# A change to a kernel

A Trainium2 kernel in raw Bass. Each change is traced through the code before it is run; then its result is given, and at the end why.

## The inputs

From the reference program:

~~~python
D_MODEL = 1024
BATCH = 1
SEQ = 512
DEPTH = 2
N_A_LAYERS = max(1, DEPTH // 2)
N_B_LAYERS = DEPTH - N_A_LAYERS
DIFF_HEADS = 8
DIFF_QK_DIM = 64
DIFF_V_DIM = 2 * DIFF_QK_DIM
T5_BUCKETS = 32
T5_MAX_DISTANCE = 128
MLA_HEADS = 16
MLA_QK_NOPE = 128
MLA_QK_ROPE = 64
MLA_V_DIM = 128
MLA_Q_LORA = 512
MLA_KV_LORA = 256
ROPE_BASE = 10000.0
D_FF = 2816
CONV_WIDTH = 3
PLE_DIM = 256
Q_BLOCK = 128
RMS_EPS = 1e-6
NEG_INF = -1e30
POS_OFFSET_MAX = 1024
DEPTH_2 = 1
HEAD_DIM = 64
NSA_HEADS = 8
NSA_KV_HEADS = 2
NSA_GROUP = NSA_HEADS // NSA_KV_HEADS
CMP_BLOCK = 32
CMP_STRIDE = 16
CMP_HIDDEN = 256
SLC_BLOCK = 64
N_SELECT = 16
WINDOW = 512
NSA_Q_BLOCK = 64
N_BRANCH = 3
CONV_CHANNELS = 256
CONV_WIDTH_2 = 31
GLA_HEADS = 4
GLA_KEY_DIM = 128
GLA_VALUE_DIM = 256
GLA_GATE_RANK = 16
GLA_TAU = 16.0
GLA_CHUNK = 64
REL_BUCKETS = 32
REL_MAX_DIST = 128
D_FF_2 = -(-8 * D_MODEL // (3 * 256)) * 256
EPS = 1e-6
NEG = -1e30
BIG = 1e30
D_IN = sum(IN_SPLITS)
def setup_inputs(seed=0):
    out = dict(first_inputs(seed))
    for name, value in second_inputs(seed + 1).items():
        if name != "x":
            out[name + "_2"] = value
    return out
def setup_inputs(seed=0):
    import zlib
    import numpy as np
    out = dict(_drawn_inputs(seed))
    spreads = {}
    factors = {'a_lam_k1': 8.0,
     'a_lam_q2': 8.0,
     'kv_norm': 4.376,
     'ckv_norm': 4.806,
     'k_nope_norm': 8.0,
     'k_pe_norm': 8.0,
     'b_cq_norm': 8.0,
     'b_q_nope_norm': 8.0,
     'b_q_pe_norm': 8.0,
     'ffn_conv_b': 3.396,
     'ple_norm': 5.78,
     'mix_norm_g_2': 2.68,
     'cmp_pos_k_2': 8.0,
     'cmp_w1_k_2': 3.303,
     'cmp_b1_k_2': 64.0,
     'cmp_w2_k_2': 3.269,
     'cmp_pos_v_2': 15.627,
     'cmp_b1_v_2': 64.0,
     'conv_b_2': 23.45,
     'conv_ln_g_2': 22.548,
     'conv_ln_b_2': 64.0,
     'gla_b_alpha_2': 8.0,
     'gla_norm_g_2': 7.083,
     'ple_norm_g_2': 200.0,
     'ffn_norm_g_2': 8.0,
     'p_2': 3.754,
     'ple_w_gate_2': 5.343,
     'ple_w_proj_2': 3.758}
    for name, (base, spread) in spreads.items():
        noise = np.random.default_rng([zlib.crc32(name.encode()), seed]).standard_normal(out[name].shape)
        drawn = base * np.exp(spread * noise) if base else spread * noise
        out[name] = jnp.asarray(drawn.astype(out[name].dtype))
    for name, factor in factors.items():
        out[name] = (out[name] * factor).astype(out[name].dtype)
    return out
~~~

## The kernel

This version passes the check below. Parts that the changes do not touch are left out, as marked.

~~~python
import math
from collections import namedtuple
from contextlib import ExitStack
import concourse.bass as bass
import numpy as np
from concourse import mybir
P = 128
S = 512
D = 1024
DC = D // P
NQ = S // P
FF = 2816
FC = FF // P
# ... lines 14 to 16 left out
AH, AQK = 8, 64
LAM_INIT = 0.8 - 0.6 * math.exp(0.0)
BH, NOPE, ROPE = 16, 128, 64
QL, KVL = 512, 256
ROPE_BASE = 10000.0
CH, CKV, CD = 8, 2, 64
CMPB, CMPS, HID = 32, 16, 256
NCMP = S // CMPS - CMPB // CMPS + 1
CC, CW = 256, 31
GH, GK, GV, GCH, TAU = 4, 32, 64, 64, 16.0
NCH = S // GCH
SLOT, RING = 12 * P, 3
LEN = [(i + 1) * P for i in range(NQ)]
# ... lines 30 to 35 stand in the diff
ALU = mybir.AluOpType
ACT = mybir.ActivationFunctionType
AX = mybir.AxisListType
STREAM = [
    ("a_qkv", 3 * AH, (DC, DC), (1, 1)), ("a_wo", DC, (DC, DC), (1, 1)),
    ("ffn0_in", 2 * FC, (DC, DC), (1, 1)), ("ffn0_out", 2 * DC, (FC // 2, FC // 2), (1, 1)),
    ("ple0", DC, (DC + 2, DC + 2), (2, 2)),
    ("b_dkv", 3, (DC, DC), (1, 1)), ("b_dq", 4, (DC, DC), (1, 1)), ("b_pair", 2 * B_PAIRS, (12, 8), (3, 4)),
# ... lines 44 to 50 left out
GROUP, TILE, PER = {}, {}, {}
# ... lines 52 to 99 left out
def wait(eng, sem, value):
    if not (isinstance(value, int) and value <= 0):
        eng.wait_ge(sem, value)
# ... lines 103 to 119 left out
def build_program(nc, a, out):
    with ExitStack() as ctx:
# ... lines 122 to 129 left out
        def sem(name):
            return ctx.enter_context(nc.semaphore(name))
        lin = ctx.enter_context(nc.psum_tensor("lin", [P, 2, 512], F32))
        scores = ctx.enter_context(nc.psum_tensor("scores", [P, 2, 512], F32))
        stat = ctx.enter_context(nc.psum_tensor("stat", [P, 512], F32))
        turn = ctx.enter_context(nc.psum_tensor("turn", [P, 2, 512], F32))
        obank = ctx.enter_context(nc.psum_tensor("obank", [P, 512], F32))
# ... lines 137 to 163 left out
        def v1(name, j=0, n=1):
            c = VEC[name] + j
            return vec[:, c:c + n]
# ... lines 167 to 224 left out
        c_sc = area(at, NQ, 2, S); c_mix_hi = area_r("c_mix_hi", at, DC, S); c_gl = at; at += 8 * S
        c_z = area(at, 23, S); at += 23 * S
        c_ct = c_z[:, 8:16, :]
        c_hp = area(at, 2, S + CW - 1); at += 2 * (S + CW - 1)
        c_acc = area(at, 2, S); at += 2 * S
        c_bias = area(at, CH, S); at += CH * S
# ... lines 231 to 233 left out
        c_pts = (c_pt, g[:, :, :].rearrange("p (x j) s -> p x j s", x=2))
        turns = (turn, lin)
        onehot = area(at + 6 * S, S)[0:BUCKETS, :]
        relt = area(at + 7 * S, CH)[0:BUCKETS, :]; at += 8 * S
        c_v = area(at, 2, NQ, P); at += 2 * S
        c_ga = area(at, NQ, 24); at += NQ * 24
        c_kc = area(at, 32); at += 32
        c_vc = area(at, 2, CD); at += 2 * CD
# ... lines 242 to 317 left out
        def _(pe):
# ... lines 319 to 398 left out
            def turn_weights(src, i, dst_bank):
                for j in range(i + 1):
                    mm = pe.transpose(dst_bank[:, j * P:(j + 1) * P], src[:, j * P:(j + 1) * P], ident)
                return mm
# ... lines 403 to 405 left out
            def a_step(s, par, proj, attn, tail):
# ... lines 407 to 412 left out
                def score(k):
                    if attn:
# ... lines 415 to 418 left out
                        for c in range(2):
                            rows = slice(64 * c, 64 * c + 64)
# ... lines 421 to 450 left out
                if attn:
                    hd = s - 1
                    for k in range(NQ):
# ... lines 454 to 456 left out
                        turn_weights(a_sc[:, i, 0, :], i, turn[:, k % 2, :]).then_inc(q.a_turned, 1)
# ... lines 458 to 470 left out
            def down_sums(n):
                tiles, m = (((0, 1), ones), ((2,), ones64), ((3, 4, 5, 6), ones))[n]
                pe.wait_ge(q.bd_squared, tiles[-1] + 1)
                wait(pe, q.bd_logged, n)
# ... lines 475 to 489 left out
            pe.matmul(obank[:, :], rot, b_rt[:, 0, :], start=True, stop=True).then_inc(q.bd_rotated, 1)
            end_stage(pe, 5)
            def b_step(s, par, proj, attn):
# ... lines 493 to 502 left out
                def values(t, w, half):
                    pe.wait_ge(q.tile_taken, t - 1)
# ... lines 505 to 513 left out
                def score(x, k):
                    if attn:
# ... lines 516 to 519 left out
                        wait(pe, q.b_biased, n - 1)
                        qb = slice(i * P, (i + 1) * P)
                        rows = slice(64 * x, 64 * x + 64)
# ... lines 523 to 526 left out
                def turn_(x, *ks):
                    if attn:
                        for k in ks:
                            n, i = 8 * (s - 1) + 4 * x + k, NQ - 1 - k
                            pe.wait_ge(q.b_weights, n + 1)
                            wait(pe, q.b_tcopied, n - 1)
                            turn_weights(b_sc[:, x, i, :], i, turn[:, k % 2, :]).then_inc(q.b_turned, 1)
                def product(x):
                    if attn:
                        pe.wait_ge(q.b_tcopied, 8 * (s - 1) + 4 * x + 4)
                        if x == 0:
                            pe.wait_ge(q.tile_taken, TILE["b_pair"] + 7 * s)
                            wait(pe, q.b_otaken, 2 * s - 2)
# ... lines 540 to 546 left out
                def sums(j):
                    if proj:
                        pe.wait_ge(q.b_squared, 5 * s + j + 1)
                        wait(pe, q.b_logged, 5 * s + j)
# ... lines 551 to 555 left out
                if proj:
# ... lines 557 to 559 left out
                    pe.matmul(obank[:, :], rot, b_rt[:, 0, :], start=True, stop=True).then_inc(q.b_rotated, 1)
# ... lines 561 to 572 left out
            pe.matmul(scores[:, 1, :], walpha[32:48, :], c_z[32:48, 22, :], start=True, stop=True).then_inc(q.gl_alpha, 1)
# ... lines 574 to 580 left out
            for k in range(8):
# ... lines 582 to 584 left out
                pe.wait_ge(q.tile_taken, t - 1)
# ... lines 586 to 592 left out
            for x in range(2):
                for c in range(2):
                    mm = pe.matmul(obank[64 * x:64 * x + 64, 0:NCMP], w2c[:, c, :],
                                   c_hid[:, c, x * NCMP:(x + 1) * NCMP], start=c == 0, stop=c == 1)
            mm.then_inc(q.kc_made, 1)
            pe.wait_ge(q.kc_copied, 1)
            for x in range(2):
                for c in range(2):
                    mm = pe.matmul(obank[0:NCMP, x * CD:(x + 1) * CD], c_hid[:, 2 + c, x * NCMP:(x + 1) * NCMP],
                                   w2c[:, 2 + c, :], start=c == 0, stop=c == 1)
            mm.then_inc(q.kc_made, 1)
            pe.wait_ge(q.kc_copied, 3)
            end_stage(pe, 10)
            pe.wait_ge(q.gl_abs, 1)
            for kv in range(2):
                for t in range(4):
                    for i in range(NQ):
                        hd = 4 * kv + t
                        at_ = (t * NQ + i) * NCMP
# ... lines 612 to 629 stand in the diff
                wait(pe, q.cc_copied, hd - 1)
                for i in range(NQ):
                    mm = pe.transpose(turn[0:NCMP, hd % 2, i * P:(i + 1) * P], c_cs[:, hd, i, :], ident)
                mm.then_inc(q.cc_turned, 1)
            pe.wait_ge(q.cc_biased, 2)
# ... lines 635 to 646 stand in the diff
                        cc_turn(2 * k + 1)
                    if s == 1 and k == 0:
# ... lines 649 to 660 stand in the diff
                mm = pe.matmul(stat[:, :], ones, c_acc[:, x, :], start=x == 0, stop=x == 1)
            mm.then_inc(q.ln_summed, 1)
            pe.wait_ge(q.gl_prod, 3)
            for hd in range(GH):
                rows = slice(GK * hd, GK * hd + GK)
                b = (scores[:, 0, :], scores[:, 1, :], turn[:, 0, :], turn[:, 1, :])[hd]
                for n in range(NCH):
                    ch = slice(n * GCH, (n + 1) * GCH)
                    mm = pe.matmul(b[64 * (n % 2):64 * (n % 2) + 64, (n // 2) * GCH:(n // 2 + 1) * GCH],
                                   gl_kt[rows, ch], gl_qt[rows, ch], start=True, stop=True)
                mm.then_inc(q.gl_att, 1)
            for j in range(NQ):
                mm = pe.transpose(obank[:, j * P:(j + 1) * P], gl_kd[:, j * P:(j + 1) * P], ident)
            mm.then_inc(q.gl_kdt, 1)
            for x in range(2):
                for j in range(NQ):
                    mm = pe.transpose(lin[:, x, j * P:(j + 1) * P], c_z[:, 18 + x, j * P:(j + 1) * P], ident)
# ... lines 678 to 684 left out
            for n in range(NCH):
                rows = slice(64 * (n % 2), 64 * (n % 2) + 64)
# ... lines 687 to 692 left out
            for x in range(2):
                for odd in range(2):
                    rows = slice(64 * odd, 64 * odd + 64)
# ... lines 696 to 710 left out
            for x in range(2):
                pe.wait_ge(q.gl_sq, x + 1)
                pe.wait_ge(q.gl_sum, 2)
                wait(pe, q.gl_log, x)
# ... lines 715 to 724 left out
        def _(ve):
# ... lines 726 to 739 left out
            def add_square(norm, c):
                n = NORM[norm]
                ve.wait_ge(q.h_squared, DC * n + c + 1)
                wait(ve, q.squares_added, (DC - 1) * n + c - 1)
                ve.tensor_tensor(sq_sum, sq_sum, sq_last, ALU.add).then_inc(q.squares_added, 1)
# ... lines 745 to 771 left out
            def residual(name, norm, *gain):
                t, halves = TILE[name], name in ("ffn0_out", "ffn1_out", "ffn2_out", "b_wo")
                def add(i, k):
                    for u in range(1 + halves):
# ... lines 776 to 778 left out
                        if u:
                            ve.wait_ge(q.tile_taken, at_)
                        ve.tensor_tensor(h[:, 2 * i + k, :], lin[:, (t + j) % 2, :], h[:, 2 * i + k, :], ALU.add)\
                            .then_inc(q.tile_taken, 1)
                    return q.tile_taken, at_ + 1
                chunks(add, norm, *gain)
            def take(t, par, dst):
                ve.wait_ge(q.tile_done, t + 1)
                ve.tensor_tensor(dst, lin[:, par, :], r[:, :], ALU.mult).then_inc(q.tile_taken, 1)
            def bias_of_any_positions():
# ... lines 789 to 793 left out
                for i in range(NQ):
                    ve.tensor_scalar(a_dist[:, OFF[i]:OFF[i] + LEN[i]], posf[:, 0:LEN[i]], -1.0, posq[:, i:i + 1],
                                     ALU.mult, ALU.add).then_inc(q.bias_built, 1)
                    for hd in range(AH):
                        ve.tensor_scalar(a_bias[:, hd, OFF[i]:OFF[i] + LEN[i]], maskt[:, S - LEN[i]:S],
                                         a_tab[:, hd:hd + 1], None, ALU.add).then_inc(q.bias_built, 1)
                base = 2 + NQ * (1 + AH)
                with ve.Fori(0, BUCKETS - 1) as b:
# ... lines 802 to 805 left out
                    for hd in range(AH):
                        ve.scalar_tensor_tensor(out=a_bias[:, hd, :], in0=a_mask, scalar=a_diff[:, bass.ds(AH * b + AH + hd, 1)],
                                                in1=a_bias[:, hd, :], op0=ALU.mult, op1=ALU.add).then_inc(q.bias_built, 1)
# ... lines 809 to 817 left out
            def conv_ffn(n):
# ... lines 819 to 821 left out
                t0, f0 = TILE[f"ffn{n}_in"], 2 * FC * n
# ... lines 823 to 854 left out
            def ple(n, norm, *gain):
# ... lines 856 to 860 left out
                t0, g0 = TILE[f"ple{n}"], DC * n
# ... lines 862 to 929 left out
            def a_step(s, par, proj, attn, tail):
# ... lines 931 to 934 left out
                def biased(k):
                    if attn:
# ... lines 937 to 941 left out
                        for x in range(2):
                            ve.tensor_tensor_reduce(out=a_sc[:, i, x, 0:LEN[i]], in0=scores[:, x, 0:LEN[i]], in1=bias,
                                                    scale=-(AQK ** -0.5), scalar=3e38, op0=ALU.add, op1=ALU.min,
                                                    accum_out=nmax[:, 2 * i + x:2 * i + x + 1]).then_inc(q.a_biased, 1)
                def weights_(k):
                    if attn:
# ... lines 948 to 957 left out
                        ve.scalar_tensor_tensor(out=a_sc[:, i, 0, 0:LEN[i]], in0=a_sc[:, i, 1, 0:LEN[i]],
                                                scalar=d[:, 1:2], in1=a_sc[:, i, 0, 0:LEN[i]], op0=ALU.mult,
                                                op1=ALU.add).then_inc(q.a_weights, 1)
# ... lines 961 to 989 left out
                if attn:
                    ve.wait_ge(q.a_pv, s)
                    ve.tensor_copy(a_rawo, obank[:, :]).then_inc(q.a_otaken, 1)
# ... lines 993 to 1005 left out
            t0 = TILE["b_dkv"]
# ... lines 1007 to 1024 left out
            ve.tensor_tensor(b_rt[:, 1, :], obank[:, :], sinb[:, :], ALU.mult).then_inc(q.bd_terms, 1)
            ve.tensor_tensor(b_rt[:, 2, :], b_rt[:, 0, :], cosb[:, :], ALU.mult).then_inc(q.bd_terms, 1)
            ve.wait_ge(q.bd_terms, 2)
            ve.tensor_tensor(b_kp, b_rt[:, 1, :], b_rt[:, 2, :], ALU.add).then_inc(q.bd_terms, 1)
            end_stage(ve, 5)
            def b_step(s, par, proj, attn):
                def take_(j):
                    if proj:
                        ve.wait_ge(q.tile_done, TILE["b_pair"] + 7 * s + j + 1)
                        bank = lin[:, (TILE["b_pair"] + 7 * par + j) % 2, :]
                        if j < 5:
                            ve.tensor_copy(b_raw[:, j, :], bank).then_inc(q.tile_taken, 1)
                        else:
                            half = slice((j - 5) * 2 * P, (j - 4) * 2 * P)
                            ve.tensor_copy(b_v[:, par, :, half].rearrange("p x (j c) -> p j x c", c=P),
                                           bank.rearrange("p (j x c) -> p j x c", j=2, x=2)).then_inc(q.tile_taken, 1)
                def biased(x, k):
                    if attn:
                        n, i = 8 * (s - 1) + 4 * x + k, NQ - 1 - k
                        ve.wait_ge(q.b_scored, n + 1)
                        wait(ve, q.b_turned, n - 7)
# ... lines 1046 to 1066 left out
                def output(x):
                    if attn:
                        ve.wait_ge(q.b_pv, 2 * s - 1 + x)
                        ve.tensor_copy(b_o[:, 2 * (s - 1) + x, :], obank[:, :]).then_inc(q.b_otaken, 1)
# ... lines 1071 to 1074 left out
                if proj:
                    ve.wait_ge(q.b_rotated, s + 1)
                    ve.tensor_tensor(b_rt[:, 1, :], obank[:, :], sinb[:, :], ALU.mult).then_inc(q.b_terms, 1)
                    ve.tensor_tensor(b_rt[:, 2, :], b_rt[:, 0, :], cosb[:, :], ALU.mult).then_inc(q.b_terms, 1)
                    ve.wait_ge(q.b_terms, 2 * s + 2)
                    ve.tensor_tensor(b_qp[:, par, :], b_rt[:, 1, :], b_rt[:, 2, :], ALU.add).then_inc(q.b_rope, 1)
# ... lines 1081 to 1086 left out
            conv_ffn(1)
            end_stage(ve, 7)
            add_square("ple1", DC - 1)
            mix_n = rounded[0]
            ple(1, "mix2", "mix2", c_mix_hi)
            end_stage(ve, 8)
            add_square("mix2", DC - 1)
            for c in range(DC):
# ... lines 1095 to 1112 stand in the diff
                for half in range(2):
                    rows = slice(64 * half, 64 * half + 64)
                    for over in range(2):
                        pos = vec[rows, VEC["cmp_pos"] + 16 * (k // 2) + 8 * over:VEC["cmp_pos"] + 16 * (k // 2) + 8 * over + 8]
                        ins = ve.tensor_tensor(c_zp[rows, k // 2, 8 * over:8 * over + 8, (k % 2) * NCMP:(k % 2 + 1) * NCMP],
                                               z[rows, half::2, over:over + NCMP],
                                               pos.unsqueeze(2).broadcast_to([64, 8, NCMP]), ALU.add)
                        ins.then_inc(q.zp_made, 1)
            for k in range(4):
                t = TILE["c_cmp"] + 2 * k
                ve.wait_ge(q.tile_done, t + 1)
                ve.tensor_copy(c_hid[:, k, :], lin[:, t % 2, 0:2 * NCMP]).then_inc(q.tile_taken, 1)
                ve.wait_ge(q.tile_done, t + 2)
                ve.wait_ge(q.tile_taken, t + 1)
                ve.tensor_tensor(c_hid[:, k, :], lin[:, (t + 1) % 2, 0:2 * NCMP], c_hid[:, k, :], ALU.add)\
                    .then_inc(q.tile_taken, 1)
# ... lines 1129 to 1138 left out
            ve.tensor_tensor_scan(gl_b, gl_reset, gl_l, 0.0, ALU.mult, ALU.add).then_inc(q.gl_scan, 1)
# ... lines 1140 to 1146 left out
            for i in range(NQ):
                n = min(NCMP, 7 + 8 * i)
                first = S - P - P * i + CMPB - 1
                ve.tensor_copy(c_cb[:, :, i, 0:n], c_bias[:, :, first:first + CMPS * (n - 1) + 1:CMPS]).then_inc(q.cb_made, 1)
            ve.wait_ge(q.cb_made, 1 + NQ)
            ve.wait_ge(q.kc_made, 1)
            ve.tensor_copy(c_kc[:, 0:NCMP], obank[:, 0:NCMP]).then_inc(q.kc_copied, 1)
            ve.wait_ge(q.kc_made, 2)
            for x in range(2):
                ve.tensor_copy(c_vc[0:NCMP, x, :], obank[0:NCMP, x * CD:(x + 1) * CD]).then_inc(q.kc_copied, 1)
            end_stage(ve, 10)
            for kv in range(2):
                ve.wait_ge(q.cc_scored, kv + 1)
                ve.scalar_tensor_tensor(
                    out=c_cs[:, 4 * kv:4 * kv + 4, :, :].rearrange("p h i n -> p (h i n)"), in0=scores[:, kv, 0:4 * NQ * NCMP],
                    scalar=-1.0, in1=c_cb[:, 4 * kv:4 * kv + 4, :, :].rearrange("p h i n -> p (h i n)"),
# ... lines 1163 to 1167 left out
            ve.tensor_tensor(cs3, cs3, c_cmin.unsqueeze(2).broadcast_to([P, CH * NQ, NCMP]), ALU.subtract)\
                .then_inc(q.cc_reduced, 1)
            ve.wait_ge(q.cc_exped, 1)
            ve.tensor_reduce(c_cden, cs3, AX.X, ALU.add).then_inc(q.cc_reduced, 1)
            ve.wait_ge(q.cc_reduced, 3)
            ve.reciprocal(c_cden, c_cden).then_inc(q.cc_recip, 1)
            ve.wait_ge(q.cc_recip, 1)
            ve.wait_ge(q.gates_made, 1)
            d3 = c_cden.rearrange("p (h i) -> p h i", i=NQ)
            ve.tensor_tensor(d3, d3, c_ga[:, :, :].rearrange("p i (h b) -> p h i b", b=3)[:, :, :, 0], ALU.mult)\
                .then_inc(q.cc_recip, 1)
            ve.wait_ge(q.cc_recip, 2)
            ve.tensor_scalar(d3[:, :, 0], d3[:, :, 0], v1("first_block"), None, ALU.mult).then_inc(q.cc_recip, 1)
# ... lines 1181 to 1196 stand in the diff
            def weights_(n):
                s, i = n // 4, NQ - 1 - n % 4
                d = den[:, 2 * i:2 * i + 2]
# ... lines 1200 to 1206 stand in the diff
                                     ALU.mult).then_inc(q.c_weights, 1)
            for s in range(CH):
                if s in (4, 6):
                    c_output((s - 4) // 2)
                for k in range(NQ):
                    n, i = 4 * s + k, NQ - 1 - k
                    ve.wait_ge(q.c_scored, n + 1)
# ... lines 1214 to 1226 stand in the diff
            end_stage(ve, 11)
            ve.memset(gl_bds[:, :, :], 0.0).then_inc(q.gl_scale, 1)
            ve.wait_ge(q.gl_scale, 3)
            ve.wait_ge(q.ln_summed, 1)
            for x in range(2):
                ve.scalar_tensor_tensor(out=c_acc[:, x, :], in0=stat[:, :], scalar=-1.0 / CC, in1=c_acc[:, x, :],
                                        op0=ALU.mult, op1=ALU.add).then_inc(q.ln_cent, 1)
            ve.wait_ge(q.gl_exps, 4)
            ve.scalar_tensor_tensor(out=gl_qt, in0=c_z[:, 16, :], scalar=GK ** -0.5, in1=gl_t[:, 0, :], op0=ALU.mult,
                                    op1=ALU.mult).then_inc(q.gl_prod, 1)
            ve.tensor_tensor(gl_kt, c_z[:, 17, :], gl_t[:, 1, :], ALU.mult).then_inc(q.gl_prod, 1)
            ve.tensor_tensor(gl_kd, c_z[:, 17, :], gl_e[:, 1, :], ALU.mult).then_inc(q.gl_prod, 1)
            for hd in range(GH):
                b = (scores[:, 0, :], scores[:, 1, :], turn[:, 0, :], turn[:, 1, :])[hd]
# ... lines 1241 to 1244 left out
            ve.tensor_copy(gl_kdt[:, :, :].rearrange("p j c -> p (j c)"), obank[:, :]).then_inc(q.gl_kdc, 1)
# ... lines 1246 to 1253 left out
            for n in range(NCH):
                b = (scores[:, 0, :], scores[:, 1, :])[n % 2]
                ve.wait_ge(q.gl_u, n + 1)
                for hd in range(GH):
                    rows = slice(GK * hd, GK * hd + GK)
                    ve.tensor_copy(gl_us[rows, n, :], b[rows, hd * GV:(hd + 1) * GV]).then_inc(q.gl_uc, 1)
            ve.wait_ge(q.gl_uc, 4 * NCH)
            ve.memset(gl_st[:, 0, :], 0.0).then_inc(q.gl_state, 1)
            for n in range(1, NCH):
                ve.wait_ge(q.gl_state, n)
                ve.scalar_tensor_tensor(out=gl_st[:, n, :], in0=gl_st[:, n - 1, :], scalar=gl_dn[:, n - 1:n],
                                        in1=gl_us[:, n - 1, :], op0=ALU.mult, op1=ALU.add).then_inc(q.gl_state, 1)
            ve.wait_ge(q.gl_state, NCH)
            for hd in range(GH):
                rows = slice(GK * hd, GK * hd + GK)
                ve.tensor_copy(gl_bds[rows, :, hd * GV:(hd + 1) * GV], gl_st[rows, :, :]).then_inc(q.gl_bd, 1)
            for x in range(2):
                ve.wait_ge(q.gl_out, 5 + x)
                ve.tensor_copy(gl_o[:, x, :], (stat, obank)[x][:, :]).then_inc(q.gl_sum, 1)
# ... lines 1273 to 1279 left out
            for x in range(2):
# ... lines 1281 to 1284 left out
                ve.wait_ge(q.gl_silu, x + 1)
# ... lines 1286 to 1293 left out
            t0 = TILE["ffn2_in"]
            def gated(i, u):
                ve.wait_ge(q.tile_done, t0 + 2 * u + 1 + 4 * i)
                ve.tensor_tensor(f_c[:, 2 * u, :], lin[:, (t0 + 2 * u) % 2, :], r[:, :], ALU.mult)\
                    .then_inc(q.tile_taken, 1)
                ve.wait_ge(q.tile_done, t0 + 2 * u + 2 + 4 * i)
                ve.tensor_tensor(f_c[:, 2 * u + 1, :], lin[:, (t0 + 2 * u + 1) % 2, :], r[:, :], ALU.mult)\
                    .then_inc(q.tile_taken, 1)
                ve.wait_ge(q.tile_taken, t0 + 2 * u + 2 + 4 * i)
# ... lines 1303 to 1318 left out
        def _(ac):
# ... lines 1320 to 1329 left out
            def square(norm, c, sem_, value):
# ... lines 1331 to 1334 left out
                else:
                    dst = sq_last
                    wait(ac, q.squares_added, (DC - 1) * n + c - 1)
# ... lines 1338 to 1348 left out
            def factor(name):
                n = NORM[name]
                ac.wait_ge(q.h_summed, n + 1)
                ac.activation(lnr[:, :], stat[:, :], ACT.Ln, bias=eps[:, 0:1], scale=1.0 / D).then_inc(q.r_logged, 1)
                ac.wait_ge(q.r_logged, n + 1)
                ac.activation(r[:, :], lnr[:, :], ACT.Exp, scale=-0.5).then_inc(q.r_ready, 1)
            def inv_sqrt(dst, n, summed, logged, factor_, summed_v, logged_v):
                ac.wait_ge(summed, summed_v)
                ac.activation(dst, stat[:, :], ACT.Ln, bias=eps[:, 0:1], scale=1.0 / n).then_inc(logged, 1)
                ac.wait_ge(logged, logged_v)
                ac.activation(dst, dst, ACT.Exp, scale=-0.5).then_inc(factor_, 1)
            def conv_ffn(n):
                factor(f"ffn{n}")
                t0, f0 = TILE[f"ffn{n}_in"], 2 * FC * n
                def pair(i, u):
                    for j in range(2):
# ... lines 1365 to 1369 left out
                        ac.wait_ge(q.tile_taken, t0 + k + 1 + 4 * i)
                        wait(ac, q.f_through, FC * n + 2 * i + u - 1)
                        ac.activation(f_c[:, k, :], f_u[:, k, 2:S + 2], ACT.Identity, bias=vec[:, w + 3:w + 4],
                                      scale=vec[:, w + 2:w + 3]).then_inc(q.f_first, 1)
                def silu(p):
                    ac.wait_ge(q.f_conv, 2 * f0 + 4 * p + 4)
                    wait(ac, q.f_through, FC * n + p - 1)
                    ac.activation(f_sg[:, p % 2, :], f_c[:, 2 * (p % 2) + 1, :], ACT.Silu).then_inc(q.f_silu, 1)
# ... lines 1378 to 1381 left out
            def ple(n, norm, stage):
                factor(f"ple{n}")
                t0, g0 = TILE[f"ple{n}"], DC * n
                def sigmoid(i, j):
                    before(GROUP[f"ple{n}"] + j + 2 * i)
                    ac.wait_ge(q.tile_taken, t0 + 2 * j + 1 + 4 * i)
                    ac.activation(p_sg[:, j, :], p_gp[:, j, :], ACT.Sigmoid).then_inc(q.ple_sigmoid, 1)
# ... lines 1389 to 1415 left out
            def a_step(s, par, proj, attn, tail):
                hd = s - 1
                def squared(j):
                    if proj:
                        ac.wait_ge(q.tile_taken, TILE["a_qkv"] + 3 * s + j + 1)
# ... lines 1421 to 1482 left out
            for j in range(7):
                before(GROUP["b_dkv"] + j)
                ac.wait_ge(q.tile_taken, TILE["b_dkv"] + j + 1)
# ... lines 1486 to 1490 left out
            def b_step(s, par, proj, attn):
                def squared(j):
                    if proj:
                        ac.wait_ge(q.tile_taken, TILE["b_pair"] + 7 * s + j + 1)
# ... lines 1495 to 1510 left out
                def turned(x, *ks):
                    if attn:
                        for k in ks:
# ... lines 1514 to 1517 left out
                            ac.activation(b_pt[:, 0:i + 1, i * P:(i + 1) * P],
                                          turn[:, k % 2, 0:LEN[i]].rearrange("p (j c) -> p j c", c=P), ACT.Copy)\
# ... lines 1520 to 1528 left out
            b_steps(ac, b_step)
            ac.wait_ge(q.b_otaken, BH)
            out_highs(b_o, b_o_hi, (BH - 2, BH - 1))
            residual_squares("b_wo", "ffn1", 6)
            conv_ffn(1)
            residual_squares("ffn1_out", "ple1", 7)
            ac.dma_start(onehot, a["onehot"]).then_inc(q.extra_in, 16)
            ac.dma_start(relt, a["relt"]).then_inc(q.extra_in, 16)
# ... lines 1537 to 1550 stand in the diff
                .then_inc(q.gates_made, 1)
            for x in range(2):
                ac.wait_ge(q.c_vturned, x + 1)
                ac.activation(c_v[:, x, :, :].rearrange("p j c -> p (j c)"), turn[:, x, :], ACT.Copy)\
                    .then_inc(q.c_vcopied, 1)
            ac.wait_ge(q.gl_alpha, 1)
            ac.activation(gl_x, scores[:, 1, :], ACT.Identity, bias=v1("b_alpha")).then_inc(q.gl_abs, 1)
            ac.wait_ge(q.gl_abs, 1)
            ac.activation(gl_l, gl_x, ACT.Abs).then_inc(q.gl_abs, 1)
            ac.wait_ge(q.gl_abs, 2)
            ac.activation(gl_l, gl_l, ACT.Exp, scale=-1.0).then_inc(q.gl_exp, 1)
            ac.wait_ge(q.gl_exp, 1)
            ac.activation(gl_l, gl_l, ACT.Ln, bias=ones[:, 0:1]).then_inc(q.gl_ln, 1)
            for k in range(4):
                before(GROUP["c_cmp"] + 2 * k)
                before(GROUP["c_cmp"] + 2 * k + 1)
                ac.wait_ge(q.tile_taken, TILE["c_cmp"] + 2 * k + 2)
                ac.activation(c_hid[:, k, :], c_hid[:, k, :], ACT.Silu, bias=v1("cmp_b1", k)).then_inc(q.hid_act, 1)
# ... lines 1569 to 1571 left out
            ac.activation(cs3, cs3, ACT.Exp, scale=-(CD ** -0.5)).then_inc(q.cc_exped, 1)
            for s in range(CH + 1):
                for k in range(NQ):
                    i = NQ - 1 - k
                    if s < CH:
                        n = 4 * s + k
                        for x in range(2):
                            ac.wait_ge(q.c_biased, 2 * n + x + 1)
# ... lines 1580 to 1582 left out
                    if s == 0:
                        for hd in (2 * k, 2 * k + 1):
                            ac.wait_ge(q.cc_turned, hd + 1)
                            ac.activation(c_ct[0:NCMP, hd, :], turn[0:NCMP, hd % 2, :], ACT.Copy).then_inc(q.cc_copied, 1)
                    if s > 0:
                        for x in range(2):
                            ac.wait_ge(q.c_turned, 8 * (s - 1) + 2 * k + x + 1)
                            if k == 0 and x == 0:
                                wait(ac, q.c_pv, s - 2)
                            ac.activation(c_pts[(s - 1) % 2][:, x, 0:i + 1, i * P:(i + 1) * P],
                                          turns[k % 2][:, x, 0:LEN[i]].rearrange("p (j c) -> p j c", c=P), ACT.Copy)\
                                .then_inc(q.c_tcopied, 1)
# ... lines 1595 to 1598 left out
            ac.activation(gl_t[:, 1, :], gl_b, ACT.Exp, scale=-1.0).then_inc(q.gl_exps, 1)
# ... lines 1600 to 1602 left out
            for x in range(2):
                ac.wait_ge(q.ln_cent, x + 1)
                ac.activation(gl_s[:, x, :], c_acc[:, x, :], ACT.Square).then_inc(q.ln_sq, 1)
            out_highs(low, g_hi, range(NQ))
            ac.wait_ge(q.ln_summed, 2)
            ac.activation(gl_e[:, 2, :], stat[:, :], ACT.Ln, bias=eps[:, 0:1], scale=1.0 / CC).then_inc(q.ln_logged, 1)
            ac.wait_ge(q.ln_logged, 1)
            ac.activation(gl_e[:, 2, :], gl_e[:, 2, :], ACT.Exp, scale=-0.5).then_inc(q.ln_logged, 1)
# ... lines 1611 to 1622 left out
            t0 = TILE["ffn2_in"]
            def gate(i, u):
                before(GROUP["ffn2_in"] + 2 * u + 4 * i)
                ac.wait_ge(q.tile_taken, t0 + 2 * u + 1 + 4 * i)
                wait(ac, q.f_through, 2 * FC + 2 * i + u - 1)
                ac.activation(f_sg[:, u, :], f_c[:, 2 * u, :], ACT.Silu).then_inc(q.s_gate, 1)
# ... lines 1629 to 1654 left out
def _blocks(w):
    k, m = w.shape
    return w.reshape(k // P, P, m // P, P).transpose(2, 1, 0, 3).reshape(m // P, P, k)
# ... lines 1658 to 1678 left out
def _lay_out(x):
# ... lines 1680 to 1697 left out
        return np.stack([_blocks(first), _blocks(second)], axis=1).reshape(2 * FC, P, D)
    def ple(gate, proj):
        return np.concatenate([_blocks(gate), _blocks(proj)], axis=2)
# ... lines 1701 to 1710 left out
    a["w_b_dq"] = _blocks(f["b_w_dq"][0])
# ... lines 1712 to 1714 left out
    for n in range(B_PAIRS):
        up = np.concatenate([uq[:, n, 0, :NOPE], uq[:, n, 1, :NOPE], uq[:, n, 0, NOPE:], uq[:, n, 1, NOPE:]], axis=1)
        kv = np.concatenate([ukv[:, n, 0, :NOPE], ukv[:, n, 1, :NOPE], ukv[:, n, 0, NOPE:], ukv[:, n, 1, NOPE:]], axis=1)
        keys, values = _blocks(kv)[:2], kv[:, 2 * NOPE:]
        values = values.reshape(KVL // P, P, 2 * P).transpose(1, 0, 2).reshape(P, -1)
        pair += [_side_by_side(_blocks(up)), np.pad(np.concatenate([_side_by_side(keys), values], axis=1), ((0, 0), (0, 4 * P)))]
    a["w_b_pair"] = np.stack(pair)
    a["w_b_wo"] = _halves(_blocks(f["b_w_o"][0]))
    w = f["w_in_2"][0]
    splits = [512, 128, 128, 128, 128, 128, 128, 24, 512, 128, 128, 256, 16, 256]
    nq, kc, vc, ks, vs, kw, vw, ng, cu, gq, gk, gv, ga, gr = np.split(w, np.cumsum(splits)[:-1], axis=1)
    heads = [nq[:, CD * i:CD * (i + 1)] for i in range(CH)]
    cols = [c for t in range(4) for c in (heads[t], heads[t + 4])] + [ks, kw, vs, vw]
    for m in (kc, vc):
# ... lines 1729 to 1737 stand in the diff
        t = np.concatenate([f["ffn_conv_w"][n], f["ffn_conv_b"][n][None]])
        t = t.reshape(4, 2, FC, P).transpose(3, 2, 1, 0)
        return t.reshape(P, -1)
    inv = np.exp(np.float32(-math.log(ROPE_BASE)) * np.arange(ROPE // 2, dtype=np.float32) * np.float32(2.0 / ROPE))
    dw = f["conv_w_2"][0]
    vecs = {
        "attn0": _columns(f["attn_norm"][0]), "attn1": _columns(f["attn_norm"][1]), "kv": _columns(f["kv_norm"]),
        "ffn0": _columns(f["ffn_norm"][0]), "ffn1": _columns(f["ffn_norm"][1]),
# ... lines 1746 to 1751 left out
        "inv_freq": np.tile(inv, 4).reshape(P, 1), "conv0": conv(0), "conv1": conv(1),
        "cmp_b1": np.concatenate([_columns(f["cmp_b1_k_2"][0]), _columns(f["cmp_b1_v_2"][0])], axis=1),
        "cmp_pos": np.concatenate([f[n][0].reshape(16, P).T for n in ("cmp_pos_k_2", "cmp_pos_v_2")], axis=1),
        "dw": dw.reshape(CW, 2, P).transpose(2, 1, 0).reshape(P, -1), "dw_b": _columns(f["conv_b_2"][0]),
        "ln_g": _columns(f["conv_ln_g_2"][0]), "ln_b": _columns(f["conv_ln_b_2"][0]),
        "b_alpha": _columns(f["gla_b_alpha_2"][0]), "gla_g": _columns(f["gla_norm_g_2"][0]),
        "t5_start": np.tile(np.array(bucket_starts(), np.float32), (P, 1)),
# ... lines 1759 to 1776 left out
~~~

## The check

Each version is built for the chip and then run in the instruction-level simulator with its race detector on. The run must end, and the outputs must be finite and agree with the reference within bounds. A version can fail by a data race, a semaphore race, a deadlock, NaN or inf, wrong values, a read of memory that it has not written, or a refusal by the build. The simulator fills memory that was never written with NaN and refuses most reads of bytes that still belong to an earlier tile.

## Change 1, to the kernel above

~~~diff
--- before.py
+++ after.py
@@ -30,6 +30,7 @@
 OFF = [sum(LEN[:i]) for i in range(NQ)]
 CAUSAL = sum(LEN)
 B_PAIRS = BH // 2
+C_IN = [14, 15, 12, 13, 8, 9, 10, 11, 22, 6, 7, 18, 19, 16, 17, 20, 21, 4, 5, 0, 1, 2, 3]
 F32 = mybir.dt.float32
 F32R = mybir.dt.float32r
 I32 = mybir.dt.int32
@@ -612,18 +613,21 @@
                         mm = pe.matmul(scores[:, kv, at_:at_ + NCMP], c_z[64 * kv:64 * kv + 64, t, i * P:(i + 1) * P],
                                        c_kc[64 * kv:64 * kv + 64, 0:NCMP], start=True, stop=True)
                 mm.then_inc(q.cc_scored, 1)
-            def c_out_product(hd, j):
-                out_rows = slice(64 * (hd % 2), 64 * (hd % 2) + 64)
-                kv = hd // 4
+            def c_out_product(s, j):
+                t, x = s // 2, s % 2
                 if j == 0:
-                    pe.wait_ge(q.c_tcopied, 8 * hd + 8)
-                    wait(pe, q.c_otaken, hd // 2)
-                for x in range(2):
-                    pe.matmul(obank[out_rows, j * P:S], c_v[:, x, j, kv * CD:(kv + 1) * CD],
-                              c_pts[hd % 2][:, x, j, j * P:S], start=j == 0 and x == 0, stop=False)
+                    pe.wait_ge(q.c_tcopied, 8 * s + 8)
+                    if x == 0:
+                        wait(pe, q.c_otaken, t)
+                for kv in range(2):
+                    mm = pe.matmul(obank[CD * kv:CD * kv + CD, j * P:S], c_v[:, x, j, kv * CD:(kv + 1) * CD],
+                                   c_pts[x][:, kv, j, j * P:S], start=j == 0 and x == 0, stop=False)
+                if j == NQ - 1 and x == 1:
+                    for kv in range(2):
+                        mm = pe.matmul(obank[CD * kv:CD * kv + CD, :], c_vc[0:NCMP, kv, :], c_ct[0:NCMP, t + 4 * kv, :],
+                                       start=False, stop=True)
                 if j == NQ - 1:
-                    pe.matmul(obank[out_rows, :], c_vc[0:NCMP, kv, :], c_ct[0:NCMP, hd, :],
-                              start=False, stop=True).then_inc(q.c_pv, 1)
+                    mm.then_inc(q.c_pv, 1)
             def cc_turn(hd):
                 pe.wait_ge(q.cc_scaled, 1)
                 pe.wait_ge(q.c_vcopied, 2)
@@ -635,12 +639,18 @@
             for s in range(CH + 2):
                 for k in range(NQ):
                     i = NQ - 1 - k
+                    if 0 < s <= CH:
+                        n = 4 * (s - 1) + k
+                        pe.wait_ge(q.c_weights, 2 * n + 2)
+                        for x in range(2):
+                            wait(pe, q.c_tcopied, 2 * n - 3 + x)
+                            turn_weights(c_sc[:, i, x, :], i, turns[n % 2][:, x, :]).then_inc(q.c_turned, 1)
                     if s < CH:
-                        rows = slice(64 * (s // 4), 64 * (s // 4) + 64)
                         wait(pe, q.c_biased, 8 * s + 2 * k)
-                        for x in range(2):
-                            mm = pe.matmul(scores[:, x, 0:LEN[i]], c_z[rows, s % 4, i * P:(i + 1) * P],
-                                           c_z[rows, 4 + x, 0:LEN[i]], start=True, stop=True)
+                        for kv in range(2):
+                            rows = slice(64 * kv, 64 * kv + 64)
+                            mm = pe.matmul(scores[:, kv, 0:LEN[i]], c_z[rows, s // 2, i * P:(i + 1) * P],
+                                           c_z[rows, 4 + s % 2, 0:LEN[i]], start=True, stop=True)
                         mm.then_inc(q.c_scored, 1)
                     if s == 0:
                         cc_turn(2 * k)
@@ -649,12 +659,6 @@
                         pe.wait_ge(q.cc_copied, CH)
                     if s > 1:
                         c_out_product(s - 2, k)
-                    if 0 < s <= CH:
-                        n = 4 * (s - 1) + k
-                        pe.wait_ge(q.c_weights, 2 * n + 2)
-                        for x in range(2):
-                            wait(pe, q.c_tcopied, 2 * n - 3 + x)
-                            turn_weights(c_sc[:, i, x, :], i, turns[n % 2][:, x, :]).then_inc(q.c_turned, 1)
             end_stage(pe, 11)
             pe.wait_ge(q.conv_step, 2 * CW)
             for x in range(2):
@@ -1095,18 +1099,30 @@
                 remainder(c_mix_hi, g_lo, "mix2", c, mix_n, q.h_gained)
             ve.wait_ge(q.r_ready, NORM["mix2"] + 1)
             t0 = TILE["c_in"]
-            def c_take(j, jj):
+            def conv_tap(k):
+                x, j = k % 2, k // 2
+                if j == 0:
+                    ve.wait_ge(q.c_glu, 3)
+                    ve.tensor_scalar(c_acc[:, x, :], c_hp[:, x, 0:S], v1("dw", CW * x), v1("dw_b", x), ALU.mult,
+                                     ALU.add).then_inc(q.conv_step, 1)
+                elif j < CW:
+                    ve.wait_ge(q.conv_step, k - 1)
+                    ve.scalar_tensor_tensor(out=c_acc[:, x, :], in0=c_hp[:, x, j:j + S], scalar=v1("dw", CW * x + j),
+                                            in1=c_acc[:, x, :], op0=ALU.mult, op1=ALU.add).then_inc(q.conv_step, 1)
+            ve.memset(c_hp[:, :, 0:CW - 1], 0.0).then_inc(q.c_glu, 1)
+            taps = 0
+            for j, z in enumerate(C_IN):
                 ve.wait_ge(q.tile_done, t0 + j + 1)
-                ve.tensor_tensor(c_z[:, j, :], lin[:, (t0 + jj) % 2, :], r[:, :], ALU.mult).then_inc(q.tile_taken, 1)
-            for i in range(0, 11):
-                for u in range(2):
-                    c_take(2 * i + u, u)
-            c_take(22, 22)
-            ve.memset(c_hp[:, :, 0:CW - 1], 0.0).then_inc(q.c_glu, 1)
-            for x in range(2):
-                ve.wait_ge(q.c_sigmoid, x + 1)
-                ve.tensor_tensor(c_hp[:, x, CW - 1:], c_z[:, 12 + x, :], c_acc[:, x, :], ALU.mult)\
-                    .then_inc(q.c_glu, 1)
+                ve.tensor_tensor(c_z[:, z, :], lin[:, (t0 + j) % 2, :], r[:, :], ALU.mult).then_inc(q.tile_taken, 1)
+                if z in (12, 13):
+                    ve.wait_ge(q.c_sigmoid, z - 11)
+                    ve.wait_ge(q.tile_taken, t0 + j + 1)
+                    ve.tensor_tensor(c_hp[:, z - 12, CW - 1:], c_z[:, z, :], c_acc[:, z - 12, :], ALU.mult)\
+                        .then_inc(q.c_glu, 1)
+                if j >= 4:
+                    for k in range(taps, min(2 * CW, taps + 4)):
+                        conv_tap(k)
+                    taps = min(2 * CW, taps + 4)
             end_stage(ve, 9)
             for k in range(4):
                 z = c_z[:, 8 + k, :].rearrange("p (n l) -> p l n", l=CMPS)
@@ -1181,16 +1197,6 @@
             ve.wait_ge(q.cc_recip, 3)
             ve.tensor_tensor(cs3, cs3, c_cden.unsqueeze(2).broadcast_to([P, CH * NQ, NCMP]), ALU.mult)\
                 .then_inc(q.cc_scaled, 1)
-            def conv_tap(k):
-                x, j = k % 2, k // 2
-                if j == 0:
-                    ve.wait_ge(q.c_glu, 3)
-                    ve.tensor_scalar(c_acc[:, x, :], c_hp[:, x, 0:S], v1("dw", CW * x), v1("dw_b", x), ALU.mult,
-                                     ALU.add).then_inc(q.conv_step, 1)
-                elif j < CW:
-                    ve.wait_ge(q.conv_step, k - 1)
-                    ve.scalar_tensor_tensor(out=c_acc[:, x, :], in0=c_hp[:, x, j:j + S], scalar=v1("dw", CW * x + j),
-                                            in1=c_acc[:, x, :], op0=ALU.mult, op1=ALU.add).then_inc(q.conv_step, 1)
             def c_output(pair_):
                 ve.wait_ge(q.c_pv, 2 * pair_ + 2)
                 ve.tensor_copy(low[:, pair_, :], obank[:, :]).then_inc(q.c_otaken, 1)
@@ -1200,7 +1206,8 @@
                 ve.wait_ge(q.c_exped, 2 * n + 2)
                 ve.reciprocal(d, d).then_inc(q.c_recip, 1)
                 ve.wait_ge(q.c_recip, n + 1)
-                ve.tensor_tensor(d, d, c_ga[:, i, 3 * s + 1:3 * s + 3], ALU.mult).then_inc(q.c_gated, 1)
+                gate_ = c_ga[:, i, :].rearrange("p (kv t b) -> p kv t b", kv=2, b=3)[:, :, s // 2, 1 + s % 2]
+                ve.tensor_tensor(d, d, gate_, ALU.mult).then_inc(q.c_gated, 1)
                 ve.wait_ge(q.c_gated, n + 1)
                 for x in range(2):
                     ve.tensor_scalar(c_sc[:, i, x, 0:LEN[i]], c_sc[:, i, x, 0:LEN[i]], d[:, x:x + 1], None,
@@ -1214,13 +1221,11 @@
                     wait(ve, q.c_turned, 2 * n - 6)
                     for x in range(2):
                         ve.tensor_tensor_reduce(out=c_sc[:, i, x, 0:LEN[i]], in0=scores[:, x, 0:LEN[i]],
-                                                in1=c_bias[:, s, S - LEN[i]:S], scale=-(CD ** -0.5), scalar=3e38,
+                                                in1=c_bias[:, s // 2 + 4 * x, S - LEN[i]:S], scale=-(CD ** -0.5), scalar=3e38,
                                                 op0=ALU.add, op1=ALU.min,
                                                 accum_out=nmax[:, 2 * i + x:2 * i + x + 1]).then_inc(q.c_biased, 1)
                     if n:
                         weights_(n - 1)
-                    for j in range(2):
-                        conv_tap(2 * n + j)
             weights_(4 * CH - 1)
             for pair_ in (2, 3):
                 c_output(pair_)
@@ -1537,14 +1542,14 @@
             ple(1, "mix2", 8)
             load_p(2)
             factor("mix2")
-            for j in range(23):
+            for j, z in enumerate(C_IN):
                 before(GROUP["c_in"] + j)
-                if j in (14, 15):
+                if z in (14, 15):
                     ac.wait_ge(q.tile_taken, TILE["c_in"] + j + 1)
-                    ac.activation(c_acc[:, j - 14, :], c_z[:, j, :], ACT.Sigmoid).then_inc(q.c_sigmoid, 1)
-                if j in (20, 21):
+                    ac.activation(c_acc[:, z - 14, :], c_z[:, z, :], ACT.Sigmoid).then_inc(q.c_sigmoid, 1)
+                if z in (20, 21):
                     ac.wait_ge(q.tile_taken, TILE["c_in"] + j + 1)
-                    ac.activation(c_z[:, j, :], c_z[:, j, :], ACT.Silu).then_inc(q.gl_silu, 1)
+                    ac.activation(c_z[:, z, :], c_z[:, z, :], ACT.Silu).then_inc(q.gl_silu, 1)
             end_stage(ac, 9)
             ac.wait_ge(q.gates_turned, 1)
             ac.activation(c_ga[:, :, :], stat[:, :].rearrange("p (i c) -> p i c", c=P)[:, :, 0:24], ACT.Sigmoid)\
@@ -1729,9 +1734,11 @@
         for x in range(CKV):
             cols += [m[:, CD * x:CD * (x + 1)]] * 2
     cols += [cu, gq, gk, gv, gr, ng, np.zeros((D, 8), w.dtype), ga, np.zeros((D, 80), w.dtype)]
-    a["w_c_in"] = _blocks(np.concatenate(cols, axis=1))
+    a["w_c_in"] = _blocks(np.concatenate(cols, axis=1))[C_IN]
     a["w_c_cmp"] = _halves(np.concatenate([_blocks(f["cmp_w1_k_2"][0]), _blocks(f["cmp_w1_v_2"][0])]))
-    a["w_c_out"] = _blocks(f["w_out_2"][0])
+    w = f["w_out_2"][0]
+    heads = [w[CD * i:CD * (i + 1)] for i in range(CH)]
+    a["w_c_out"] = _blocks(np.concatenate([heads[t + 4 * kv] for t in range(4) for kv in range(2)] + [w[CD * CH:]]))
     def twice(v):
         return np.concatenate([v, v]).reshape(P, 1)
     def conv(n):
~~~

### Trace

1. The hunks in order.
 - `C_IN`: a 23-entry list used as a tile order.
 - PE `c_out_product`: step s now means head pair t = s//2 and branch x = s%2; touches `obank`, `c_pts`, `c_v`, `c_vc`, `c_ct`, `c_pv`, `c_otaken`.
 - PE main loop: score operands change (`scores` banks 0 and 1), and the `turn_weights` block moves from the end of the trip to its start (`turn`, `lin`, `c_weights`, `c_tcopied`, `c_turned`), with a removal hunk for the old place.
 - DVE stage 9: takes follow `C_IN`; GLU products and `conv_tap` move in (`c_z`, `c_hp`, `c_acc`, `c_glu`, `conv_step`).
 - DVE stage 11: `conv_tap` is removed; gate slice and bias index change.
 - ACT stage 9: sigmoid and silu follow `C_IN`.
 - Host: `w_c_in` permuted, `w_c_out` rows permuted.

2. Is `C_IN` a permutation? 14,15,12,13 | 8,9,10,11 | 22 | 6,7 | 18,19 | 16,17 | 20,21 | 4,5 | 0..3 gives 23 distinct values over 0..22. `_blocks(...)[C_IN]` puts block `C_IN[j]` at stream position j, and DVE writes `c_z[:, z, :]` from `lin[:, (t0 + j) % 2, :]`. The old bank was `(t0 + u) % 2` with j = 2i+u, the same parity. The PE loop that fills these tiles is left out.

3. Does the GLU get its operands? At j=0 and 1, z=14 and 15 are taken; ACT waits `tile_taken` to TILE+1 and TILE+2 and writes `c_acc[:, 0]`, `c_acc[:, 1]`. At j=2, z=12: DVE waits `c_sigmoid` 1, then `tile_taken` t0+3, then multiplies. At j=3, `c_sigmoid` 2. ACT reaches those sigmoids without needing tiles 2 and 3 from DVE, so nothing circular shows. Silu for z=20, 21 waits positions j+1 = 16 and 17, which are those takes.

4. Are all taps issued, and in order? Trips j=4..22 are 19; four taps each reach 62 on trip 16 (j=19), cut by `min(2 * CW, taps + 4)`. Tap 0 waits `c_glu` 3, counted by the memset and two GLU products, so the sigmoid values in `c_acc` have been read before they are overwritten. Tap 2 waits `conv_step` 1 and tap 61 waits 60: each follows the previous tap on the same x. PE still waits 2*CW = 62. `c_acc` now lives through stage 10; the printed allocation gives it its own 2*S after `c_hp`, before `c_bias`. Any alias would be in left-out lines and is not counted.

5. Scores. s=0: t=0, keys block 4 (ks); s=1: block 5 (kw); s=7: query block 3, block 5. Query block t holds heads t and t+4 on rows 0-63 and 64-127, and the key block holds the two kv heads on the same rows. The two matmuls use different row tiles; could they write one bank together? They write `scores[:, 0]` and `scores[:, 1]`, each 512 fp32 = 2 KiB, so separate banks. One increment on the later matmul suffices, since the Trainium skill states that MATMULs complete in program order. Bias `s // 2 + 4 * x` and gate view (kv, t, b) at `s // 2, 1 + s % 2` name the same heads and branch.

6. Output product. For t=0: s'=0 (x=0) starts at j=0 in both 64-row halves of `obank`; s'=1 continues without start and adds `c_ct` for heads 0 and 4 at j=3. The halves are different quadrants, and the Trainium skill gives the written bits per bank and quadrant, so the second start does not clear the first. `c_pv` rises once per s'. `c_output(0)` waits 2; s'=2 waits `c_otaken` 1; s'=6 waits 3, supplied after `weights_(31)` by `c_output(2)`, which needs `c_pv` 6 from s'=5 at PE s=7. It closes. `c_pts[x]` matches ACT's `c_pts[(s - 1) % 2]`, and reuse is held by `wait(ac, q.c_pv, s - 2)`. `w_c_out` rows follow the order head t, t+4.

7. Moved `turn_weights`: can it deadlock? Trip n does turn n-4 before score n. Weights n-4 come in DVE trip n-3, which needs only score n-3, already issued. `c_tcopied` for m=n-4 asks for copies through m-2 = n-6, done in ACT trip n-2. DVE trip n waits `c_turned` 2n-6, meaning turns through n-4, which PE now issues before score n. Trip n=16: turn 12, DVE wants 26 = 2*13. No cycle.

8. What else used the turn banks before the first turn? At s=0, `cc_turn(hd)` transposes into `turn[0:NCMP, hd % 2, ...]`, waiting `cc_copied, hd - 1`. The last, hd=6 and hd=7, wait 5 and 6, so only heads 0..5 are known copied. Heads 6 and 7 lie in `turn` banks 0 and 1 until ACT's `ac.activation(c_ct[0:NCMP, hd, :], turn[0:NCMP, hd % 2, :], ACT.Copy)` at s=0, k=3.
 The guard is `if s == 1 and k == 0:` followed by `pe.wait_ge(q.cc_copied, CH)`. In the old order it stood before the turn block; now the turn block stands above it in the same trip.

9. First trip after that, s=1, k=0: n = 0, i = 3. PE waits `c_weights` 2; `c_tcopied` thresholds are -3 and -2, dropped by `wait`. Then `turn_weights(c_sc[:, 3, x, :], 3, turns[0][:, x, :])` writes all 512 columns of `turn[:, 0]` and `turn[:, 1]`.
 Does `c_weights` 2 imply the copies of heads 6 and 7? It comes from `weights_(0)`, in DVE trip 1, which needs `c_exped` 2 from ACT trip 0. ACT copies heads 6 and 7 only in trip 3, after `c_biased` 8 and `cc_turned` 7 and 8. PE's score at s=0, k=3 already waited `c_biased` 6, i.e. DVE trip 2, which follows `weights_(0)` on the same queue. So the `c_weights` wait does not hold PE back at all in practice.
 Is there another chain? `c_biased` is raised by DVE; the only ACT count PE took in cc_turn that bears on these copies is `cc_copied` 6. No order exists between the ACT reads of heads 6 and 7 and the PE writes.

10. The ACT read and PE write touch the same PSUM bank and quadrants with nothing between them; the Trainium skill calls simultaneous access of that kind a bank collision. If PE goes first, the copied `c_ct` would also be wrong for heads 6 and 7. The missing order exists on every schedule, and values would go wrong only as a consequence.

11. Ranking: the unordered overwrite of `turn` at PE s=1, k=0 is the only fault found; stage 9, the gates, the bias and the output weights close. The forecast is a data race on `turn` between PE transposes of step 0 and ACT's copies of compressed-branch heads 6 and 7.

Verdict before the run: it fails with a data race (chance of passing: 4 in 100).

### Result

The version failed with a data race.

~~~text
PsumBankConflict: PSUM bank conflict (core 0): Activation READ(turn) and the earlier PE WRITE(turn) both use PSUM bank 5, partitions 0-31, and nothing orders them: the earlier instruction is PE instruction #6970 and engine Activation is only synchronized with PE instructions through #6962.
Prior Instruction I-9018 :  PE Matmult out=[dt.float32@turn_set+384:[[1024, 128], [1, 128]]] in=[dt.float32@consts_60_set+256:[[1024, 128], [1, 128]], dt.float32@arena_64_set+3456:[[29824, 128], [1, 128]]] start_tensor_calc=True stop_tensor_calc=True is_transpose=True tile_size=(128, 128) tile_position=(0, 0)  update:S[c_turned]++1
Current Instruction I-18225 : ACT Activation wait:S[cc_turned]>=7 out=[dt.float32@arena_64_set+11264:[[29824, 31], [1, 512]]] in=[dt.float32@turn_set:[[1024, 31], [1, 512]], 0, 1, 0] func=ActivationFunctionType.Copy  update:S[cc_copied]++1
~~~

## Trying a fix

Steps 8 to 10 found this. Bank 5 is `turn[:, 0]`; `cc_turned` >= 7 marks head 6's copy. PE #6962 ends head 6's transposes; #6970, four for head 7 later, ends the x = 0 turn of n = 0. The `cc_copied` wait must precede that turn.

~~~diff
--- before.py
+++ after.py
@@ -642,4 +642,6 @@
                     if 0 < s <= CH:
                         n = 4 * (s - 1) + k
+                        if n == 0:
+                            pe.wait_ge(q.cc_copied, CH)
                         pe.wait_ge(q.c_weights, 2 * n + 2)
                         for x in range(2):
@@ -656,6 +658,4 @@
                         cc_turn(2 * k)
                         cc_turn(2 * k + 1)
-                    if s == 1 and k == 0:
-                        pe.wait_ge(q.cc_copied, CH)
                     if s > 1:
                         c_out_product(s - 2, k)
~~~

All eight copies now finish before PE overwrites either `turn` bank, and still before any product reads `c_ct`. The earlier wait cannot close a cycle: the copies of heads 6 and 7 need `c_biased` 8, which needs only scores 0 to 3, and `cc_turned` 8, all issued in step 0. The remaining risk is a fault hidden behind the first, such as an overlap of `c_acc` with a left-out stage 10 area; the printed counts close, so a pass is likely. Chance of passing: 86 in 100.

The patched version passed the check.

The run confirms that waiting for `cc_copied` 8 before the first turn clears the race; it was not run on a chip. This is a cure. Score 4 now also waits for the copies of heads 6 and 7, which it does not need. The wait could also stand right after the last `cc_turn`. The forecast's "needs only scores 0 to 3" is false: DVE trip 3 also follows `weights_(1)`, which waits for `c_exped` 4. The increments of `c_exped` stand in left-out lines; the patched run ended, so that further wait closed no cycle.

## Why change 1 failed

The Trainium skill's PSUM page gives the rule: two engines on one bank and quadrant at once collide, so the copies of heads 6 and 7 must be ordered before the next PE write to their bank and quadrant. Before the change, the one-time `cc_copied` wait stood above the turns in the same trip and gave that order. A chip is exposed to the same collision, or to head 6 or 7 data overwritten before it is copied (not run).

The trace in hindsight. The forecast was right, and steps 8 and 9 decided it. The message names the bank of head 6; head 7 in the other bank is the same gap, not reported, and the moved wait covers both. Step 7's "needs only score n-3" is too narrow: DVE trip n-3 also waits `c_turned` 2(n-3)-6, the turns through n-7, and its `weights_(n - 4)` waits `c_exped`; PE issued those turns in earlier trips, so no cycle follows. Step 2 rested on a left-out PE loop and step 4 on left-out allocation lines; the patched version keeps both, so those doubts are settled for the simulator, along with the reordered stage 9, scores, output product and gates.

To carry over. When a block that writes a shared PSUM bank is moved earlier in a loop trip, list the one-time waits it now precedes, and check at the first trip, where the steady-state thresholds are zero or negative, whether anything else orders the bank's previous readers.
